# A change to a kernel

A Trainium2 kernel in raw Bass. Each change is traced through the code before it is run; then its result is given, and at the end why.

## The inputs

From the reference program:

~~~python
D_MODEL = 1024
BATCH = 1
SEQ = 1024
DEPTH = 2
DEC_BATCH = 8
DEC_SEQ = 8
PAST_LEN = 1024
PAGE_SIZE = 128
N_SB_LAYERS = (DEPTH + 1) // 2
N_RET_LAYERS = DEPTH // 2
H_A = 8
HD_A = 64
W_A = H_A * HD_A
SB_BIAS_INIT = -6.0
H_B = 4
DK_B = 128
DV_B = 128
F_B = H_B * DK_B
W_B = H_B * DV_B
H_C = 4
DK_C = 256
DV_C = 512
QK_C = H_C * DK_C
W_C = H_C * DV_C
W_EVEN_IN = 4 * W_A + 2 * F_B + 2 * W_B
W_EVEN_MIX = W_A + W_B
W_ODD_IN = 2 * QK_C + 2 * W_C
SPLITS_EVEN = (W_A, 2 * W_A, 3 * W_A, 4 * W_A, 4 * W_A + F_B, 4 * W_A + 2 * F_B, 4 * W_A + 2 * F_B + W_B)
SPLITS_ODD = (QK_C, 2 * QK_C, 2 * QK_C + W_C)
Q_BLOCK = 128
HGRN_CHUNK = 64
RET_CHUNK = 128
ROPE_BASE = 10000.0
NORM_EPS = 1e-6
kernel_name = 'stickbreak_hgrn2_retention_decoder_step'
_drawn_inputs = setup_inputs
def setup_inputs(seed: int = 0) -> dict:
    key = jax.random.key(seed)
    ks = jax.random.split(key, 17)
    f32 = jnp.float32
    n_pages = PAST_LEN // PAGE_SIZE
    n_used = DEC_BATCH * n_pages
    n_pool = (5 * n_used + 3) // 4
    nrm = jax.random.normal
    x_prompt = nrm(ks[0], (BATCH, SEQ, D_MODEL), f32)
    x_sample = nrm(ks[1], (DEC_BATCH, DEC_SEQ, D_MODEL), f32)
    cache_k = nrm(ks[2], (N_SB_LAYERS, n_pool, PAGE_SIZE, H_A, HD_A), f32)
    cache_v = nrm(ks[3], (N_SB_LAYERS, n_pool, PAGE_SIZE, H_A, HD_A), f32)
    page_table = jax.random.permutation(ks[4], n_pool)[:n_used].reshape(DEC_BATCH, n_pages).astype(jnp.int32)
    state_hgrn = 0.5 * nrm(ks[5], (N_SB_LAYERS, DEC_BATCH, H_B, DK_B, DV_B), f32)
    state_ret = 0.5 * nrm(ks[6], (N_RET_LAYERS, DEC_BATCH, H_C, DK_C, DV_C), f32)
    norm_g = 1.0 + 0.1 * nrm(ks[7], (DEPTH, D_MODEL), f32)
    w_in_even = nrm(ks[8], (N_SB_LAYERS, D_MODEL, W_EVEN_IN), f32) * D_MODEL ** -0.5
    w_out_even = nrm(ks[9], (N_SB_LAYERS, W_EVEN_MIX, D_MODEL), f32) * W_EVEN_MIX ** -0.5
    q_norm_g = 1.0 + 0.1 * nrm(ks[10], (N_SB_LAYERS, HD_A), f32)
    k_norm_g = 1.0 + 0.1 * nrm(ks[11], (N_SB_LAYERS, HD_A), f32)
    sb_logit_bias = SB_BIAS_INIT + 0.1 * nrm(ks[16], (N_SB_LAYERS, H_A), f32)
    hgrn_lower_bounds = 0.5 * nrm(ks[12], (N_SB_LAYERS + 1, F_B), f32)
    hgrn_out_norm_g = 1.0 + 0.1 * nrm(ks[13], (N_SB_LAYERS, DV_B), f32)
    w_in_odd = nrm(ks[14], (N_RET_LAYERS, D_MODEL, W_ODD_IN), f32) * D_MODEL ** -0.5
    w_out_odd = nrm(ks[15], (N_RET_LAYERS, W_C, D_MODEL), f32) * W_C ** -0.5
    return {'x_prompt': x_prompt, 'x_sample': x_sample, 'cache_k': cache_k, 'cache_v': cache_v,
            'page_table': page_table, 'state_hgrn': state_hgrn, 'state_ret': state_ret,
            'norm_g': norm_g, 'w_in_even': w_in_even, 'w_out_even': w_out_even,
            'q_norm_g': q_norm_g, 'k_norm_g': k_norm_g, 'sb_logit_bias': sb_logit_bias,
            'hgrn_lower_bounds': hgrn_lower_bounds,
            'hgrn_out_norm_g': hgrn_out_norm_g, 'w_in_odd': w_in_odd, 'w_out_odd': w_out_odd}
def setup_inputs(seed=0):
    import zlib
    import numpy as np
    out = dict(_drawn_inputs(seed))
    spreads = {}
    factors = {'q_norm_g': 64.0, 'sb_logit_bias': 64.0, 'cache_k': 8.0, 'cache_v': 8.0}
    for name, (base, spread) in spreads.items():
        noise = np.random.default_rng([zlib.crc32(name.encode()), seed]).standard_normal(out[name].shape)
        drawn = base * np.exp(spread * noise) if base else spread * noise
        out[name] = __import__('jax').numpy.asarray(drawn.astype(out[name].dtype))
    for name, factor in factors.items():
        out[name] = (out[name] * factor).astype(out[name].dtype)
    return out
~~~

## The kernel

This version passes the check below. Parts that the changes do not touch are left out, as marked.

~~~python
from contextlib import ExitStack, contextmanager
import numpy as np
import concourse.bass as bass
from concourse import mybir
F32 = mybir.dt.float32
F32R = mybir.dt.float32r
I32 = mybir.dt.int32
ACT = mybir.ActivationFunctionType
ALU = mybir.AluOpType
AX_X = mybir.AxisListType.X
P = 128
D = 1024
KD = D // P
TP = 1024
NS, LS = 8, 8
TS = NS * LS
T = TP + TS
NT = TP // P + 1
HA, DA = 8, 64
WA = HA * DA
HB, DB = 4, 128
WB = HB * DB
HC, DK, DV = 4, 256, 512
# ... lines 24 to 27 left out
W_ODD = 2 * HC * DK + 2 * WC
# ... lines 29 to 31 left out
WBLK = 256
GROUPS = [(0, 364), (364, 362), (726, 362)]
@contextmanager
def repeat(engine, n):
    if n == 1:
        yield 0
    else:
        with engine.Fori(0, n) as i:
            yield i
def load_exp_ln(nc):
    nc.scalar.add_instruction(mybir.InstLoadActFuncSet(
# ... lines 43 to 50 stand in the diff
    with nc.cleanup_on_exit(), ExitStack() as ctx:
        sb = lambda n, s, d=F32: ctx.enter_context(nc.sbuf_tensor(f"{tag}_{n}", s, d))
        sem = lambda n: nc.alloc_semaphore(f"{tag}_{n}")
        even = tag == "even"
        bank = [ctx.enter_context(nc.psum_tensor(f"{tag}_bank{i}", [P, 512], F32)) for i in range(NBANK)]
        turn = [ctx.enter_context(nc.psum_tensor(f"{tag}_turn{i}", [P, 4, P], F32)) for i in range(2)]
        h_hi = sb("h_hi", [P, KD, T], F32R)
        h_lo = sb("h_lo", [P, KD, T], F32R)
# ... lines 59 to 61 left out
        ssum = sb("ssum", [P, NT])
        std = sb("std", [P, NT])
        rstd = sb("rstd", [P, NT])
        gain = sb("gain", [P, KD])
        h_f = sb("h_f", [P, 2, 4, P])
# ... lines 67 to 83 stand in the diff
            sin = sb("sin", [P, T])
            rot = sb("rot", [P, 4, 364])
        const_in = sem("const_in")
        x_load = [sem("x_load0"), sem("x_load1")]
        sumsq_done, std_done, rstd_done, xn_done = sem("sumsq"), sem("std"), sem("rstd"), sem("xn")
        turned, gained, hi_done, lo_done = sem("turned"), sem("gained"), sem("hi"), sem("lo")
        raw_in = [sem("raw0"), sem("raw1")]
        w_hi_done, w_split, w_used = sem("w_hi"), sem("w_split"), sem("w_used")
        w_at_hand = sem("w_at_hand")
        full = sem("full")
        free = sem("free")
        staged = sem("staged")
        left_tm = [sem(f"left_tm{i}") for i in range(NSTAGE)]
        left_fm = [sem("left_fm0"), sem("left_fm1")]
        eps_set = sem("eps_set")
        head_sq_done, head_ss_done, head_std_done, head_rstd_done, head_n_done = (
            sem("hsq"), sem("hss"), sem("hstd"), sem("hrstd"), sem("hn"))
        NBLK = 2 * sum(n for _, n, _ in segments)
        NCONST = 16 * 4
# ... lines 103 to 116 stand in the diff
            sp.dma_start(gain[:], gain_dram, allow_slow_non_contiguous=True).then_inc(const_in, 16)
            if even:
                for i in range(2):
                    sp.dma_start(qk_gain[:, i, :], qk_gain_dram[i].to_broadcast([P, DA])).then_inc(const_in, 16)
            else:
                sp.dma_start(cos[:], consts["cos"]).then_inc(const_in, 16)
                sp.dma_start(sin[:], consts["sin"]).then_inc(const_in, 16)
            for t in range(NT):
                if t >= 2:
                    sp.wait_ge(xn_done, t - 1)
                sp.dma_start(x_in[0:rows_of(t), t % 2, :], x_of(t)).then_inc(x_load[t % 2], 16)
                if t in (1, 2):
                    sp.dma_start(raw[:, t - 1, :, :], w_rows[:, 4 * (t - 1):4 * t, 0:WBLK]).then_inc(raw_in[t - 1], 16)
            with sp.Fori(1, NBLK) as b:
                for half in range(2):
                    sp.wait_ge(w_split, 2 * b + half - 1)
                    sp.dma_start(raw[:, half, :, :],
# ... lines 134 to 151 stand in the diff
            def transpose_tile(t):
                r = rows_of(t)
                pe.wait_ge(xn_done, t + 1)
                for k in range(2):
                    if t >= 1:
                        pe.wait_ge(gained, 2 * t + k - 1)
                    for c in range(4):
# ... lines 159 to 220 stand in the diff
                act.sem_inc(left_tm[i], 16)
            for i in range(2):
                act.sem_inc(left_fm[i], 16)
            def cast_hi(t, k):
# ... lines 225 to 230 stand in the diff
                act.wait_ge(x_load[t % 2], 16 * (t // 2 + 1))
                nc.scalar.activation(square[0:r, :], x_in[0:r, t % 2, :], ACT.Square,
                                     accum_out=ssum[0:r, t:t + 1]).then_inc(sumsq_done, 1)
                act.wait_ge(sumsq_done, t + 1)
                nc.scalar.activation(std[0:r, t:t + 1], ssum[0:r, t:t + 1], ACT.Sqrt,
                                     bias=eps[0:r, :], scale=1.0 / D).then_inc(std_done, 1)
                if t >= 1:
                    cast_hi(t - 1, 0)
                    cast_hi(t - 1, 1)
# ... lines 240 to 290 stand in the diff
        def _(dve):
            nc.vector.memset(eps[:], EPS).then_inc(eps_set, 1)
            dve.sem_inc(head_ss_done, 2)
            dve.sem_inc(staged, 1)
            def gain_and_split(t):
                r = rows_of(t)
                for k in range(2):
# ... lines 298 to 301 left out
                    dve.tensor_tensor(h_f[:, k, :, 0:r], turn[k][:, :, 0:r],
                                      gain[:, 4 * k:4 * k + 4].unsqueeze(2).to_broadcast([P, 4, r]), ALU.mult).then_inc(gained, 1)
                for k in range(2):
                    hi = h_hi[:, 4 * k:4 * k + 4, t * P:t * P + r]
# ... lines 306 to 311 stand in the diff
                dve.wait_ge(std_done, t + 1)
                dve.reciprocal(rstd[0:r, t:t + 1], std[0:r, t:t + 1]).then_inc(rstd_done, 1)
                dve.wait_ge(rstd_done, t + 1)
                if t >= 2:
                    dve.wait_ge(turned, 2 * t - 2)
                dve.tensor_scalar(x_n[0:r, t % 2, :], x_in[0:r, t % 2, :], rstd[0:r, t:t + 1], None,
                                  ALU.mult).then_inc(xn_done, 1)
                if t >= 1:
                    gain_and_split(t - 1)
# ... lines 321 to 373 stand in the diff
        self.NU = 2 * NPAGE
        self.table = sb("page_table", [1, NS * NPAGE], I32)
        self.k = [sb(f"k_page{i}", [P, self.NU, WA]) for i in range(2)]
        self.v = [sb(f"v_page{i}", [P, self.NU, WA]) for i in range(2)]
# ... lines 378 to 398 left out
def attend_prompt(nc, q_tm, k_tm, v_tm, gate_fm, bias_dram, mix_fm, consts, pages):
    with nc.cleanup_on_exit(), ExitStack() as ctx:
        sb = lambda n, s, d=F32: ctx.enter_context(nc.sbuf_tensor(f"ap_{n}", s, d))
        sem = lambda n: nc.alloc_semaphore(f"ap_{n}")
        NQ = 512
# ... lines 404 to 415 left out
        biases = sb("biases", [P, HA])
        bias = sb("bias", [P, 2])
# ... lines 418 to 422 left out
        steps = [(e, half, kb, lo) for half, kb, lo in head_steps for e in range(2)]
        NSTEP = len(steps)
        opens = [kb == (7 if half else 3) for _, half, kb, _ in steps]
        closes = [kb == 0 for _, _, kb, _ in steps]
        run = [2 * (1 - half) + e for e, half, _, _ in steps]
# ... lines 428 to 438 left out
        NPAIR = HA // 2
# ... lines 440 to 445 left out
        def _(sp):
            for dst, name in ((ident, "ident"), (tri, "tri"), (mask, "mask")):
                sp.dma_start(dst[:], consts[name]).then_inc(const_in, 16)
            sp.dma_start(biases[:], bias_dram.to_broadcast([P, HA])).then_inc(const_in, 16)
            for p in range(NPAIR):
                cols = slice(p * P, p * P + P)
                sp.wait_ge(turned, 4 * p + 1)
                sp.dma_start(qk_in[:, 0, :, :], q_tiles[:, :, cols]).then_inc(qk_load, 16)
                sp.dma_start(qk_in[:, 1, :, :], k_tiles[:, :, cols]).then_inc(qk_load, 16)
                sp.wait_ge(v_held, p + 1)
                sp.dma_start(v_in[:], v_tiles[:, :, cols]).then_inc(v_load, 16)
                sp.wait_ge(mixed, 4 * p + 4)
                sp.wait_ge(mix_left, 16 * p + 16)
                sp.dma_start(gate[:], gate_fm[cols, 0:TP]).then_inc(gate_load, 16)
# ... lines 460 to 464 left out
        def _(pool):
            with pool.Fori(0, NPAIR) as p:
                for i in range(NSTEP):
# ... lines 468 to 470 left out
                    nc.gpsimd.tensor_tensor(k_lo[:, m, lo:NQ], carry[:, i % NC, lo:NQ], k_hi[:, m, lo:NQ].bitcast(F32),
                                            ALU.subtract).then_inc(carry_split, 1)
        @block.tensor
        def _(pe):
# ... lines 475 to 479 left out
            with pe.Fori(0, NPAIR) as p:
# ... lines 481 to 488 left out
                for i in range(0, NSTEP + PV, 2):
                    if i < NSTEP:
                        _, half, kb, lo = steps[i]
                        pe.wait_ge(w_done, NSTEP * p + i + 2)
                        keys, queries = slice(kb * P, kb * P + P), slice(half * NQ + lo, (half + 1) * NQ)
                        for j, (kk, qq) in enumerate(((qk_hi, qk_hi), (qk_hi, qk_lo), (qk_lo, qk_hi))):
                            for e in range(2):
                                rows = slice(DA * e, DA * e + DA)
                                mm = pe.matmul(z[(i + e) % NZ][:, lo:NQ], kk[rows, 1, keys], qq[rows, 0, queries],
                                               start=(j == 0), stop=(j == 2))
                                if j == 2 and kb < 4 * half:
                                    mm.then_inc(logits, 1)
                        if kb >= 4 * half:
# ... lines 502 to 504 left out
                    for j in range(i - LAG, i - LAG + 2):
                        if not 0 <= j < NSTEP:
                            continue
# ... lines 508 to 512 left out
                        if not opens[j]:
                            before = steps[j - 2][3]
                            for part in (k_hi, k_lo):
                                mm = pe.matmul(z[j % NZ][:, before:NQ], rest_r[:], part[:, (j - 2) % ND, before:NQ],
                                               start=False, stop=True, skip_group_check=True)
                        mm.then_inc(summed, 1)
                    for j in range(i - PV, i - PV + 2):
                        if not 0 <= j < NSTEP:
                            continue
                        e, half, kb, lo = steps[j]
                        rows = slice(DA * e, DA * e + DA)
# ... lines 524 to 529 left out
        def _(act):
# ... lines 531 to 533 left out
            nc.scalar.activation(tri_r[:], tri[:], ACT.Copy, scale=-1.0).then_inc(rounded, 1)
            nc.scalar.copy(ident_r[:], ident[:]).then_inc(rounded, 1)
            nc.scalar.copy(mask_r[:], mask[:]).then_inc(rounded, 1)
            with act.Fori(0, NPAIR) as p:
                for i in range(4):
# ... lines 539 to 541 left out
                    nc.scalar.activation(turned_to(qk_hi, i), turn[i], ACT.Copy, scale=DA ** -0.5 if i < 2 else 1.0).then_inc(turn_hi, 1)
                act.wait_ge(bias_held, p + 1)
                for i in range(NSTEP + LAG):
                    if i < NSTEP:
# ... lines 546 to 549 left out
                        nc.scalar.activation(at, at, ACT.Ln, bias=1.0).then_inc(soft_done, 1)
                    j = i - LAG
                    if j >= 0:
# ... lines 553 to 555 left out
                        nc.scalar.activation(w[:, j % 3, lo:NQ], z[j % NZ][:, lo:NQ], ACT.Exp,
                                             bias=bias[:, e:e + 1]).then_inc(w_done, 1)
                    j = i - 1
                    if 0 <= j < NSTEP:
# ... lines 560 to 562 left out
                        nc.scalar.copy(k_hi[:, j % ND, lo:NQ], carry[:, j % NC, lo:NQ]).then_inc(carry_hi, 1)
# ... lines 564 to 566 left out
        def _(dve):
# ... lines 568 to 572 left out
            dve.tensor_scalar(rest_r[:], tri[:], -1.0, None, ALU.add).then_inc(rounded, 1)
            with dve.Fori(0, NPAIR) as p:
# ... lines 575 to 578 left out
                dve.tensor_copy(bias[:], biases[:, bass.ds(2 * p, 2)]).then_inc(bias_held, 1)
                for i in range(4):
                    hi = turned_to(qk_hi, i).bitcast(F32)
                    dve.wait_ge(turn_hi, 4 * p + i + 1)
                    dve.scalar_tensor_tensor(turned_to(qk_lo, i), turn[i], DA ** -0.5 if i < 2 else 1.0, hi,
                                             ALU.mult, ALU.subtract).then_inc(turn_read, 1)
                dve.wait_ge(bias_held, p + 1)
                for i in range(NSTEP + PV):
                    if i < NSTEP:
# ... lines 588 to 590 left out
                        dve.tensor_scalar(soft[:, i % NK, lo:NQ], z[i % NZ][:, lo:NQ], bias[:, e:e + 1], CAP,
                                          ALU.add, ALU.min).then_inc(capped, 1)
                    j = i - 1
                    if 0 <= j < NSTEP:
# ... lines 595 to 597 left out
                        ins = dve.scalar_tensor_tensor(carry[:, j % NC, lo:NQ], z[j % NZ][:, lo:NQ], bias[:, e:e + 1],
                                                       soft[:, j % NK, lo:NQ], ALU.add, ALU.max).then_inc(drop_done, 1)
# ... lines 600 to 602 left out
                        else:
                            before = steps[j - 2][3]
                            dve.wait_ge(drop_done, NSTEP * p + j + 2)
                            dve.wait_ge(carry_done, NSTEP * p + j - 1)
                            dve.tensor_tensor(carry[:, j % NC, before:NQ], carry[:, (j - 2) % NC, before:NQ],
                                              carry[:, j % NC, before:NQ], ALU.add).then_inc(carry_done, 1)
                    j = i - PV
                    if j >= 0 and closes[j]:
                        e, half, _, _ = steps[j]
                        rows = slice(DA * e, DA * e + DA)
                        cols = slice(half * NQ, half * NQ + NQ)
# ... lines 614 to 617 left out
                        dve.tensor_tensor(gate[rows, cols], o[run[j] // 2][rows, :], gate[rows, cols], ALU.mult).then_inc(mixed, 1)
def attend_samples(nc, q_tm, k_tm, v_tm, gate_fm, bias_dram, mix_fm, consts, pages):
    with nc.cleanup_on_exit(), ExitStack() as ctx:
        sb = lambda n, s, d=F32: ctx.enter_context(nc.sbuf_tensor(f"as_{n}", s, d))
        sem = lambda n: nc.alloc_semaphore(f"as_{n}")
        ps = lambda n, s: ctx.enter_context(nc.psum_tensor(f"as_{n}", s, F32))
        HP = HA // 2
        ROWS, NU = HA * LS, 2 * NPAGE
# ... lines 626 to 633 left out
        biases, bias_row, bias = sb("biases", [1, HA]), sb("bias_row", [1, 2, HA, LS]), sb("bias", [P, 1])
# ... lines 635 to 683 left out
        def _(pool):
# ... lines 685 to 688 left out
            with pool.Fori(0, NTURN) as it:
                for i in range(2):
                    pool.wait_ge(new_logits, 2 * it + 1)
                    for s in range(2):
                        for e in range(2):
                            rows = slice(DA * e, DA * e + DA)
# ... lines 695 to 700 left out
        def _(pe):
# ... lines 702 to 740 left out
            def weighted(it, i):
                n = 2 * it + i
                pe.wait_ge(soft_step, 4 * n + 5)
                for half in range(2):
                    pe.wait_ge(held_d if half else held_a, (NU + 2) * it + NU + i + 1)
                    for c in range(4):
                        g = 4 * half + c
                        mm = pe.transpose(turn[half][:, c, :], w[:, g * P:g * P + P], ident[:])
# ... lines 749 to 757 left out
                halves = [slice(s * ROWS, s * ROWS + ROWS) for s in range(2)]
# ... lines 759 to 771 left out
            with pe.Fori(0, NTURN) as it:
# ... lines 773 to 777 left out
        in_turn = lambda i, half: 2 * NU + 4 * i + half
        @block.scalar
        def _(act):
# ... lines 781 to 783 left out
            for i, dst in enumerate((qT, kT_new)):
                act.wait_ge(new_turned, i + 1)
                nc.scalar.activation(dst[:], turn[i][:, :, 0:TS], ACT.Copy, scale=DA ** -0.5 if i == 0 else 1.0).then_inc(new_held, 1)
# ... lines 787 to 813 left out
            with act.Fori(0, NTURN) as it:
                parts = iter(())
                for i in range(2):
# ... lines 817 to 821 left out
                    parts = softplus(it, i)
# ... lines 823 to 829 left out
        def _(dve):
# ... lines 831 to 840 left out
            def sums(it, i):
# ... lines 842 to 863 left out
                for j in range(2):
                    cols = slice(512 * j, 512 * j + 512)
# ... lines 866 to 873 left out
            def finish(it, i):
# ... lines 875 to 878 left out
                cols = bass.ds(n * 2 * LS, 2 * LS)
                dve.tensor_tensor(mix[:, :, cols], small[:, 0:HP * 2 * LS].rearrange("p (c t) -> p c t", c=HP), gate[:, :, cols],
                                  ALU.mult).then_inc(small_read, 1)
            with dve.Fori(0, NTURN) as it:
                parts = iter(())
                for i in range(2):
# ... lines 885 to 891 left out
                    parts = sums(it, i)
# ... lines 893 to 899 left out
def hgrn(nc, q_fm, f_fm, v_tm, gate_fm, bounds, out_gain, state_in, state_prompt, state_samples, mix_fm, consts):
    with nc.cleanup_on_exit(), ExitStack() as ctx:
        sb = lambda n, s, d=F32: ctx.enter_context(nc.sbuf_tensor(f"hg_{n}", s, d))
        two = lambda n, s: [sb(f"{n}{i}", s) for i in range(2)]
        sem = lambda n: nc.alloc_semaphore(f"hg_{n}")
        ps = lambda n, s: ctx.enter_context(nc.psum_tensor(f"hg_{n}", s, F32))
        NL, NCH, NG = 7, TP // P, 2
        NSLOT = NL + 2
        NX = 4
# ... lines 909 to 918 left out
        gain, eps = sb("gain", [P, 1]), sb("eps", [P, 1])
# ... lines 920 to 1006 left out
        def _(pool):
            def scores_slot(h, l):
# ... lines 1009 to 1016 left out
                if l < NL:
                    n = NL * h + l
                    if n >= NX:
                        before, level = divmod(n - NX, NL)
# ... lines 1021 to 1042 left out
        def _(act):
# ... lines 1044 to 1074 left out
            def squares(h, g):
                src, _, tok = outputs_of(g)
# ... lines 1077 to 1080 left out
            def scales(h, g):
                _, ss, tok = outputs_of(g)
# ... lines 1083 to 1117 left out
        def _(dve):
# ... lines 1119 to 1174 left out
            def finish(h, g):
                src, _, tok = outputs_of(g)
# ... lines 1177 to 1227 left out
        def _(pe):
            pe.wait_ge(const_in, NCONST)
            def scores_slot(h, l):
# ... lines 1231 to 1239 left out
                for c in range(NCH):
                    tok = slice(c * P, c * P + P)
# ... lines 1242 to 1318 left out
def project_out(nc, tag, mix_fm, weight, x_of, y_of):
    with nc.cleanup_on_exit(), ExitStack() as ctx:
        sb = lambda n, s, d=F32: ctx.enter_context(nc.sbuf_tensor(f"{tag}_{n}", s, d))
        sem = lambda n: nc.alloc_semaphore(f"{tag}_{n}")
        K, NH = weight.shape[0] // P, D // 512
        NRAW = 4
        bank = [[ctx.enter_context(nc.psum_tensor(f"{tag}_bank{s}{n}", [P, 512], F32)) for n in range(NH)] for s in range(2)]
        raw = sb("raw", [P, NRAW, D])
        w_hi, w_lo = sb("w_hi", [P, K, D], F32R), sb("w_lo", [P, K, D], F32R)
# ... lines 1328 to 1330 left out
        raw_in = [sem(f"raw{i}") for i in range(NRAW)]
# ... lines 1332 to 1334 left out
        full, added = sem("full"), sem("added")
        block = ctx.enter_context(nc.Block())
        w_rows = weight.rearrange("(c p) n -> p c n", p=P)
# ... lines 1338 to 1388 left out
            def product(t, slot, r):
                pe.wait_ge(m_split, t + 1)
                pe.wait_ge(added, t - 1)
                for c in range(K):
                    mm = chunk(slot, c, r)
                mm.then_inc(full, 1)
# ... lines 1395 to 1458 left out
        sb = lambda n, s, d=F32: ctx.enter_context(nc.sbuf_tensor(f"rt_{n}", s, d))
# ... lines 1460 to 1477 left out
        eps = sb("eps", [P, 1])
# ... lines 1479 to 1593 left out
            def product(out, m, v, more=False):
                for j, (a, b) in enumerate(((m[0], v[0]), (m[0], v[1]), (m[1], v[0]))):
                    mm = pe.matmul(out, a, b, start=(j == 0), stop=(j == 2 and not more))
                return mm
# ... lines 1598 to 1799 left out
    row = np.arange(P)
# ... lines 1801 to 1858 left out
    def head_fm(x, first=0):
# ... lines 1860 to 1887 left out
~~~

## The check

Each version is built for the chip and then run in the instruction-level simulator with its race detector on. The run must end, and the outputs must be finite and agree with the reference within bounds. A version can fail by a data race, a semaphore race, a deadlock, NaN or inf, wrong values, a read of memory that it has not written, or a refusal by the build. The simulator fills memory that was never written with NaN and refuses most reads of bytes that still belong to an earlier tile.

## Change 1, to the kernel above

~~~diff
--- before.py
+++ after.py
@@ -43,8 +43,10 @@
         name=nc.get_next_instruction_name(), engine=mybir.EngineType.Activation, ins=[], outs=[], act_func_set_id=6))
 def rows_of(t):
     return P if t < NT - 1 else TS
-UNITS = {"norm": 2 * NT, "copy": 2 * NT, "silu_tm": 2 * NT, "silu": 12, "plain": 12, "rotary": 12}
+UNITS = {"norm": NT, "copy": NT, "silu_tm": NT, "silu": 12, "plain": 12, "rotary": 12}
 BY_VECTOR = ("norm", "copy", "rotary")
+BY_TOKEN = ("norm", "copy", "silu_tm")
+NSLOT = 4
 NBANK = 6
 NSTAGE = 3
 def project_in(nc, tag, x_of, gain_dram, weight, segments, consts, qk_gain_dram=None):
@@ -67,17 +69,17 @@
         ident = sb("ident", [P, P])
         eps = sb("eps", [P, 1])
         raw = sb("raw", [P, 2, KD // 2, WBLK])
-        w_hi = sb("w_hi", [P, 2, KD, WBLK], F32R)
-        w_lo = sb("w_lo", [P, 2, KD, WBLK], F32R)
-        stage_tm = sb("stage_tm", [P, NSTAGE, WBLK])
+        w_hi = sb("w_hi", [P, NSLOT, KD, WBLK], F32R)
+        w_lo = sb("w_lo", [P, NSLOT, KD, WBLK], F32R)
+        stage_tm = sb("stage_tm", [P, NSTAGE, 2 * WBLK])
         if even:
             stage_fm = sb("stage_fm", [P, 2, T])
             qk_gain = sb("qk_gain", [P, 2, DA])
-            head_sq = sb("head_sq", [P, 2, WBLK])
-            head_ss = sb("head_ss", [P, 2, 4])
-            head_std = sb("head_std", [P, 2, 4])
-            head_rstd = sb("head_rstd", [P, 2, 4])
-            head_n = sb("head_n", [P, 2, WBLK])
+            head_sq = sb("head_sq", [P, 2, 2 * WBLK])
+            head_ss = sb("head_ss", [P, 2, HA])
+            head_std = sb("head_std", [P, 2, HA])
+            head_rstd = sb("head_rstd", [P, 2, HA])
+            head_n = sb("head_n", [P, 2, 2 * WBLK])
         else:
             stage_rot = sb("stage_rot", [P, 2, 2, T])
             cos = sb("cos", [P, T])
@@ -103,14 +105,23 @@
         w_rows = weight.rearrange("(c p) n -> p c n", p=P)
         block = ctx.enter_context(nc.Block())
         def starts():
-            at = dict(unit=0, tm=0, fm=0, norm=0, staged=0)
+            at = dict(pair=0, unit=0, tm=0, fm=0, norm=0, staged=0)
             for kind, n, place in segments:
                 yield kind, n, place, dict(at)
+                at["pair"] += n
                 at["unit"] += n * UNITS[kind]
-                at["tm"] += n * UNITS[kind] * (kind in ("norm", "copy", "silu_tm"))
+                at["tm"] += n * UNITS[kind] * (kind in BY_TOKEN)
                 at["fm"] += {"silu": 4, "plain": 4, "rotary": 2}.get(kind, 0) * n
                 at["norm"] += n * UNITS[kind] * (kind == "norm")
                 at["staged"] += {"norm": UNITS[kind], "rotary": 12}.get(kind, 0) * n
+        @contextmanager
+        def two_by_two(engine, n):
+            assert n == 1 or n % 2 == 0
+            if n <= 2:
+                yield [(i, i) for i in range(n)]
+            else:
+                with engine.Fori(0, n // 2) as i:
+                    yield [(2 * i + sub, sub) for sub in range(2)]
         @block.sync
         def _(sp):
             sp.dma_start(ident[:], consts["ident"]).then_inc(const_in, 16)
@@ -134,18 +145,19 @@
                                  w_rows[:, half * 4:half * 4 + 4, bass.ds(b * WBLK, WBLK)]).then_inc(raw_in[half], 16)
         @block.gpsimd
         def _(pool):
-            pool.sem_inc(w_used, 1)
-            with pool.Fori(0, NBLK // 2) as pair:
-                for slot in range(2):
-                    pool.wait_ge(w_used, 2 * pair + slot + 1)
+            pool.sem_inc(w_used, 2)
+            with pool.Fori(0, NBLK // NSLOT) as turn_of_slots:
+                for slot in range(NSLOT):
+                    if slot % 2 == 0:
+                        pool.wait_ge(w_used, 2 * turn_of_slots + slot // 2 + 2)
                     for half in range(2):
                         r = raw[:, half, :, :]
                         hi = w_hi[:, slot, half * 4:half * 4 + 4, :]
                         lo = w_lo[:, slot, half * 4:half * 4 + 4, :]
-                        pool.wait_ge(raw_in[half], 32 * pair + 16 * slot + 16)
+                        pool.wait_ge(raw_in[half], 16 * NSLOT * turn_of_slots + 16 * slot + 16)
                         pool.sem_inc(w_at_hand, 1)
                         nc.gpsimd.tensor_copy(hi, r).then_inc(w_hi_done, 1)
-                        pool.wait_ge(w_hi_done, 4 * pair + 2 * slot + half + 1)
+                        pool.wait_ge(w_hi_done, 2 * NSLOT * turn_of_slots + 2 * slot + half + 1)
                         nc.gpsimd.tensor_tensor(lo, r, hi.bitcast(F32), ALU.subtract).then_inc(w_split, 1)
         @block.tensor
         def _(pe):
@@ -159,62 +171,69 @@
                         mm = pe.transpose(turn[k][:, c, 0:r], x_n[0:r, t % 2, (4 * k + c) * P:(4 * k + c + 1) * P],
                                           ident[0:r, 0:r])
                     mm.then_inc(turned, 1)
-            def product(out, pairs, opens_block):
+            def product(out, pairs, opens_pair):
                 for j, (stationary, moving) in enumerate(pairs):
                     mm = pe.matmul(out, stationary, moving, start=(j == 0), stop=(j == len(pairs) - 1))
-                    if j == 0 and opens_block:
+                    if j == 0 and opens_pair:
                         mm.then_inc(w_used, 1)
                 return mm.then_inc(full, 1)
             def parts(h, w):
                 return ((h[0], w[0]), (h[0], w[1]), (h[1], w[0]))
             def tiles_of(kind, j):
-                if kind in ("norm", "copy", "silu_tm"):
+                if kind in BY_TOKEN:
                     return j + 1
                 g0, gn = GROUPS[j // 2 if kind == "rotary" else j % 3]
                 return -(-(g0 + gn) // P)
-            def unit(kind, at, it, s, j):
-                u = s * (UNITS[kind] // 2) + j
+            def unit(kind, at, it, sub, u):
                 pe.wait_ge(free, it * UNITS[kind] + (at["unit"] + u + 1))
-                if kind in ("norm", "copy", "silu_tm"):
-                    tok = slice(j * P, j * P + rows_of(j))
-                    out = bank[u % NBANK][0:rows_of(j), 0:WBLK]
+                of = bank[(at["unit"] + sub * UNITS[kind] + u) % NBANK]
+                pair = (at["pair"] + sub) % 2
+                if kind in BY_TOKEN:
+                    tok = slice(u * P, u * P + rows_of(u))
+                    out = of[0:rows_of(u), :].rearrange("t (s n) -> t s n", s=2)
+                    ws = slice(2 * pair, 2 * pair + 2)
                     ops = [(h, w) for c in range(KD)
-                           for h, w in parts((h_hi[:, c, tok], h_lo[:, c, tok]), (w_hi[:, s, c, :], w_lo[:, s, c, :]))]
+                           for h, w in parts((h_hi[:, c, tok], h_lo[:, c, tok]), (w_hi[:, ws, c, :], w_lo[:, ws, c, :]))]
                 else:
+                    s, j = divmod(u, 6)
                     g, f = (j // 2, j % 2) if kind == "rotary" else (j % 3, j // 3)
                     g0, gn = GROUPS[g]
-                    out = bank[u % NBANK][:, 0:gn]
+                    out = of[:, 0:gn]
                     cols = slice(f * P, f * P + P)
                     ops = [(w, h) for c in range(KD)
                            for h, w in parts((h_hi[:, c, g0:g0 + gn], h_lo[:, c, g0:g0 + gn]),
-                                             (w_hi[:, s, c, cols], w_lo[:, s, c, cols]))]
-                product(out, ops, j == 0)
+                                             (w_hi[:, 2 * pair + s, c, cols], w_lo[:, 2 * pair + s, c, cols]))]
+                product(out, ops, u == 0)
             pe.sem_inc(free, NBANK)
             pe.wait_ge(const_in, NCONST)
             first, first_n, _, first_at = next(starts())
             assert first_n == 1
             early = 0
+            early_units = UNITS[first] if first in BY_TOKEN else UNITS[first] // 2
             for t in range(NT):
                 transpose_tile(t)
-                while early < min(NBANK, UNITS[first] // 2) and tiles_of(first, early) <= t - 1:
+                while early < min(NBANK, early_units) and tiles_of(first, early) <= t - 1:
                     if early == 0:
-                        pe.wait_ge(w_split, 2)
+                        pe.wait_ge(w_split, 4 if first in BY_TOKEN else 2)
                     pe.wait_ge(lo_done, 2 * tiles_of(first, early))
                     unit(first, first_at, 0, 0, early)
                     early += 1
             pe.wait_ge(lo_done, 2 * NT)
-            pairs_before, was_by_vector = 0, True
+            was_by_vector = True
             for kind, n, _, at in starts():
                 if (kind in BY_VECTOR) != was_by_vector:
                     pe.wait_ge(free, at["unit"] + NBANK)
                 was_by_vector = kind in BY_VECTOR
-                with repeat(pe, n) as it:
-                    for s in range(2):
-                        pe.wait_ge(w_split, 4 * it + 4 * pairs_before + 2 * s + 2)
-                        for j in range(UNITS[kind] // 2):
-                            if pairs_before or s or j >= early:
-                                unit(kind, at, it, s, j)
-                pairs_before += n
+                with two_by_two(pe, n) as pairs:
+                    for it, sub in pairs:
+                        for u in range(UNITS[kind]):
+                            if kind in BY_TOKEN:
+                                if u == 0:
+                                    pe.wait_ge(w_split, 4 * it + 4 * at["pair"] + 4)
+                            elif u % 6 == 0:
+                                pe.wait_ge(w_split, 4 * it + 4 * at["pair"] + 2 * (u // 6) + 2)
+                            if at["pair"] or sub or u >= early:
+                                unit(kind, at, it, sub, u)
         @block.scalar
         def _(act):
             for i in range(NSTAGE):
@@ -225,6 +244,51 @@
                 r = rows_of(t)
                 act.wait_ge(gained, 2 * t + k + 1)
                 nc.scalar.copy(h_hi[:, 4 * k:4 * k + 4, t * P:t * P + r], h_f[:, k, :, 0:r]).then_inc(hi_done, 1)
+            def act_unit(kind, place, at, it, sub, u):
+                j = u % 6
+                r = rows_of(u) if kind in BY_TOKEN else P
+                src = bank[(at["unit"] + sub * UNITS[kind] + u) % NBANK]
+                this = it * UNITS[kind] + (at["unit"] + u + 1)
+                slot = u % NSTAGE
+                slot_left = it * (32 * UNITS[kind] // NSTAGE) + 32 * ((at["tm"] + u) // NSTAGE) + 16
+                if kind == "norm":
+                    nth = it * UNITS[kind] + (at["norm"] + u + 1)
+                    two = (at["norm"] + u) % 2
+                    act.wait_ge(full, this)
+                    act.wait_ge(head_ss_done, nth)
+                    nc.scalar.activation(head_sq[0:r, two, :], src[0:r, :], ACT.Square).then_inc(head_sq_done, 1)
+                    act.wait_ge(head_ss_done, nth + 2)
+                    nc.scalar.activation(head_std[0:r, two, :], head_ss[0:r, two, :], ACT.Sqrt,
+                                         bias=eps[0:r, :], scale=1.0 / DA).then_inc(head_std_done, 1)
+                    act.wait_ge(staged, it * UNITS[kind] + (at["staged"] + u + 1) + 1)
+                elif kind == "copy":
+                    act.wait_ge(free, this + NBANK)
+                elif kind == "silu_tm":
+                    act.wait_ge(full, this)
+                    act.wait_ge(left_tm[slot], slot_left)
+                    nc.scalar.activation(stage_tm[0:r, slot, :], src[0:r, :], ACT.Silu).then_inc(free, 1)
+                    act.wait_ge(free, this + NBANK)
+                if kind in BY_TOKEN:
+                    for s in range(2):
+                        act.dma_start(place(u, it * 2 * WBLK + s * WBLK),
+                                      stage_tm[0:r, slot, s * WBLK:(s + 1) * WBLK]).then_inc(left_tm[slot], 16)
+                s = u // 6
+                if kind in ("silu", "plain"):
+                    f, g = j // 3, j % 3
+                    row = 2 * s + f
+                    slot = row % 2
+                    g0, gn = GROUPS[g]
+                    act.wait_ge(full, this)
+                    if g == 0:
+                        act.wait_ge(left_fm[slot], it * 32 + 16 * ((at["fm"] + row) // 2) + 16)
+                    nc.scalar.activation(stage_fm[:, slot, g0:g0 + gn], src[:, 0:gn],
+                                         ACT.Silu if kind == "silu" else ACT.Copy).then_inc(free, 1)
+                    if g == 2:
+                        act.wait_ge(free, this + NBANK)
+                        act.dma_start(place(it * 4 + row), stage_fm[:, slot, :]).then_inc(left_fm[slot], 16)
+                if kind == "rotary" and j == 5:
+                    act.wait_ge(staged, it * 12 + (at["staged"] + 6 * s + 6) + 1)
+                    act.dma_start(place(it * 2 + s), stage_rot[:, s, :, :]).then_inc(left_fm[s], 16)
             act.wait_ge(eps_set, 1)
             for t in range(NT):
                 r = rows_of(t)
@@ -240,51 +304,14 @@
             cast_hi(NT - 1, 0)
             cast_hi(NT - 1, 1)
             for kind, n, place, at in starts():
-                with repeat(act, n) as it:
-                    for u in range(UNITS[kind]):
-                        s, j = divmod(u, UNITS[kind] // 2)
-                        r = rows_of(j) if kind in ("norm", "copy", "silu_tm") else P
-                        src = bank[u % NBANK]
-                        this = it * UNITS[kind] + (at["unit"] + u + 1)
-                        slot = u % NSTAGE
-                        if kind == "norm":
-                            nth = it * UNITS[kind] + (at["norm"] + u + 1)
-                            act.wait_ge(full, this)
-                            act.wait_ge(head_ss_done, nth)
-                            nc.scalar.activation(head_sq[0:r, u % 2, :], src[0:r, 0:WBLK], ACT.Square).then_inc(head_sq_done, 1)
-                            act.wait_ge(head_ss_done, nth + 2)
-                            nc.scalar.activation(head_std[0:r, u % 2, :], head_ss[0:r, u % 2, :], ACT.Sqrt,
-                                                 bias=eps[0:r, :], scale=1.0 / DA).then_inc(head_std_done, 1)
-                            act.wait_ge(staged, it * UNITS[kind] + (at["staged"] + u + 1) + 1)
-                        elif kind == "copy":
-                            act.wait_ge(free, this + NBANK)
-                        elif kind == "silu_tm":
-                            act.wait_ge(full, this)
-                            act.wait_ge(left_tm[slot], it * (16 * UNITS[kind] // NSTAGE) + 16 * ((at["tm"] + u) // NSTAGE) + 16)
-                            nc.scalar.activation(stage_tm[0:r, slot, :], src[0:r, 0:WBLK], ACT.Silu).then_inc(free, 1)
-                            act.wait_ge(free, this + NBANK)
-                        if kind in ("norm", "copy", "silu_tm"):
-                            act.dma_start(place(j, it * 2 * WBLK + s * WBLK), stage_tm[0:r, slot, :]).then_inc(left_tm[slot], 16)
-                        if kind in ("silu", "plain"):
-                            f, g = j // 3, j % 3
-                            row = 2 * s + f
-                            slot = row % 2
-                            g0, gn = GROUPS[g]
-                            act.wait_ge(full, this)
-                            if g == 0:
-                                act.wait_ge(left_fm[slot], it * 32 + 16 * ((at["fm"] + row) // 2) + 16)
-                            nc.scalar.activation(stage_fm[:, slot, g0:g0 + gn], src[:, 0:gn],
-                                                 ACT.Silu if kind == "silu" else ACT.Copy).then_inc(free, 1)
-                            if g == 2:
-                                act.wait_ge(free, this + NBANK)
-                                act.dma_start(place(it * 4 + row), stage_fm[:, slot, :]).then_inc(left_fm[slot], 16)
-                        if kind == "rotary" and j == 5:
-                            act.wait_ge(staged, it * 12 + (at["staged"] + 6 * s + 6) + 1)
-                            act.dma_start(place(it * 2 + s), stage_rot[:, s, :, :]).then_inc(left_fm[s], 16)
-            tm = sum(n * UNITS[k] for k, n, _ in segments if k in ("norm", "copy", "silu_tm"))
+                with two_by_two(act, n) as pairs:
+                    for it, sub in pairs:
+                        for u in range(UNITS[kind]):
+                            act_unit(kind, place, at, it, sub, u)
+            tm = sum(n * UNITS[k] for k, n, _ in segments if k in BY_TOKEN)
             fm = sum(n * {"silu": 4, "plain": 4, "rotary": 2}.get(k, 0) for k, n, _ in segments)
             for i in range(NSTAGE):
-                act.wait_ge(left_tm[i], 16 * (tm // NSTAGE) + 16)
+                act.wait_ge(left_tm[i], 32 * (tm // NSTAGE) + 16)
             for i in range(2):
                 act.wait_ge(left_fm[i], 16 * (fm // 2) + 16)
         @block.vector
@@ -306,6 +333,49 @@
                     dve.wait_ge(hi_done, 2 * t + k + 1)
                     dve.tensor_tensor(h_lo[:, 4 * k:4 * k + 4, t * P:t * P + r], h_f[:, k, :, 0:r],
                                       hi.bitcast(F32), ALU.subtract).then_inc(lo_done, 1)
+            heads = lambda x: x.rearrange("p (h d) -> p h d", d=DA)
+            def dve_unit(kind, at, it, sub, u, norm_segments):
+                s, j = divmod(u, 6)
+                r = rows_of(u) if kind in BY_TOKEN else P
+                src = bank[(at["unit"] + sub * UNITS[kind] + u) % NBANK]
+                this = it * UNITS[kind] + (at["unit"] + u + 1)
+                slot = u % NSTAGE
+                slot_left = it * (32 * UNITS[kind] // NSTAGE) + 32 * ((at["tm"] + u) // NSTAGE) + 16
+                if kind == "norm":
+                    nth = it * UNITS[kind] + (at["norm"] + u + 1)
+                    two = (at["norm"] + u) % 2
+                    dve.wait_ge(head_sq_done, nth)
+                    dve.tensor_reduce(head_ss[0:r, two, :], heads(head_sq[0:r, two, :]), AX_X, ALU.add).then_inc(head_ss_done, 1)
+                    dve.wait_ge(head_std_done, nth)
+                    dve.reciprocal(head_rstd[0:r, two, :], head_std[0:r, two, :]).then_inc(head_rstd_done, 1)
+                    dve.wait_ge(head_rstd_done, nth)
+                    dve.tensor_tensor(heads(head_n[0:r, two, :]), heads(src[0:r, :]),
+                                      head_rstd[0:r, two, :].unsqueeze(2).to_broadcast([r, HA, DA]), ALU.mult).then_inc(free, 1)
+                    dve.wait_ge(free, this + NBANK)
+                    dve.wait_ge(left_tm[slot], slot_left)
+                    dve.tensor_tensor(heads(stage_tm[0:r, slot, :]), heads(head_n[0:r, two, :]),
+                                      qk_gain[0:r, norm_segments, :].unsqueeze(1).to_broadcast([r, HA, DA]), ALU.mult).then_inc(staged, 1)
+                elif kind == "copy":
+                    dve.wait_ge(full, this)
+                    dve.wait_ge(left_tm[slot], slot_left)
+                    dve.tensor_copy(stage_tm[0:r, slot, :], src[0:r, :]).then_inc(free, 1)
+                elif j % 2 == 1:
+                    g0, gn = GROUPS[j // 2]
+                    scale = 1.0 if at["fm"] < HC else DK ** -0.5
+                    c, sn = cos[:, g0:g0 + gn], sin[:, g0:g0 + gn]
+                    x1, x2 = bank[(at["unit"] + sub * UNITS[kind] + u - 1) % NBANK][:, 0:gn], src[:, 0:gn]
+                    before = it * 12 + (at["staged"] + 6 * s + (j // 2) * 2)
+                    dve.wait_ge(full, this)
+                    dve.wait_ge(staged, before + 1)
+                    dve.scalar_tensor_tensor(rot[:, 0, 0:gn], x1, scale, c, ALU.mult, ALU.mult)
+                    dve.scalar_tensor_tensor(rot[:, 1, 0:gn], x1, scale, sn, ALU.mult, ALU.mult).then_inc(free, 1)
+                    dve.scalar_tensor_tensor(rot[:, 2, 0:gn], x2, scale, sn, ALU.mult, ALU.mult)
+                    dve.scalar_tensor_tensor(rot[:, 3, 0:gn], x2, scale, c, ALU.mult, ALU.mult).then_inc(free, 1)
+                    dve.wait_ge(free, this + NBANK)
+                    if j == 1:
+                        dve.wait_ge(left_fm[s], it * 16 + 16 * (at["fm"] // 2) + 16)
+                    dve.tensor_tensor(stage_rot[:, s, 0, g0:g0 + gn], rot[:, 0, 0:gn], rot[:, 2, 0:gn], ALU.subtract).then_inc(staged, 1)
+                    dve.tensor_tensor(stage_rot[:, s, 1, g0:g0 + gn], rot[:, 3, 0:gn], rot[:, 1, 0:gn], ALU.add).then_inc(staged, 1)
             dve.wait_ge(const_in, NCONST)
             for t in range(NT):
                 r = rows_of(t)
@@ -321,53 +391,12 @@
             gain_and_split(NT - 1)
             norm_segments = 0
             for kind, n, _, at in starts():
-                if kind in ("silu", "silu_tm", "plain"):
-                    continue
-                with repeat(dve, n) as it:
-                    for u in range(UNITS[kind]):
-                        s, j = divmod(u, UNITS[kind] // 2)
-                        r = rows_of(j) if kind != "rotary" else P
-                        src = bank[u % NBANK]
-                        this = it * UNITS[kind] + (at["unit"] + u + 1)
-                        slot = u % NSTAGE
-                        slot_left = it * (16 * UNITS[kind] // NSTAGE) + 16 * ((at["tm"] + u) // NSTAGE) + 16
-                        if kind == "norm":
-                            nth = it * UNITS[kind] + (at["norm"] + u + 1)
-                            heads = lambda x: x.rearrange("p (h d) -> p h d", d=DA)
-                            dve.wait_ge(head_sq_done, nth)
-                            dve.tensor_reduce(head_ss[0:r, u % 2, :], heads(head_sq[0:r, u % 2, :]), AX_X, ALU.add).then_inc(head_ss_done, 1)
-                            dve.wait_ge(head_std_done, nth)
-                            dve.reciprocal(head_rstd[0:r, u % 2, :], head_std[0:r, u % 2, :]).then_inc(head_rstd_done, 1)
-                            dve.wait_ge(head_rstd_done, nth)
-                            dve.tensor_tensor(heads(head_n[0:r, u % 2, :]), heads(src[0:r, 0:WBLK]),
-                                              head_rstd[0:r, u % 2, :].unsqueeze(2).to_broadcast([r, 4, DA]), ALU.mult).then_inc(free, 1)
-                            dve.wait_ge(free, this + NBANK)
-                            dve.wait_ge(left_tm[slot], slot_left)
-                            dve.tensor_tensor(heads(stage_tm[0:r, slot, :]), heads(head_n[0:r, u % 2, :]),
-                                              qk_gain[0:r, norm_segments, :].unsqueeze(1).to_broadcast([r, 4, DA]), ALU.mult).then_inc(staged, 1)
-                        elif kind == "copy":
-                            dve.wait_ge(full, this)
-                            dve.wait_ge(left_tm[slot], slot_left)
-                            dve.tensor_copy(stage_tm[0:r, slot, :], src[0:r, 0:WBLK]).then_inc(free, 1)
-                        elif j % 2 == 1:
-                            g0, gn = GROUPS[j // 2]
-                            scale = 1.0 if at["unit"] < HC * DK // (2 * WBLK) * UNITS[kind] else DK ** -0.5
-                            c, sn = cos[:, g0:g0 + gn], sin[:, g0:g0 + gn]
-                            x1, x2 = bank[(u - 1) % NBANK][:, 0:gn], src[:, 0:gn]
-                            before = it * 12 + (at["staged"] + 6 * s + (j // 2) * 2)
-                            dve.wait_ge(full, this)
-                            dve.wait_ge(staged, before + 1)
-                            dve.scalar_tensor_tensor(rot[:, 0, 0:gn], x1, scale, c, ALU.mult, ALU.mult)
-                            dve.scalar_tensor_tensor(rot[:, 1, 0:gn], x1, scale, sn, ALU.mult, ALU.mult).then_inc(free, 1)
-                            dve.scalar_tensor_tensor(rot[:, 2, 0:gn], x2, scale, sn, ALU.mult, ALU.mult)
-                            dve.scalar_tensor_tensor(rot[:, 3, 0:gn], x2, scale, c, ALU.mult, ALU.mult).then_inc(free, 1)
-                            dve.wait_ge(free, this + NBANK)
-                            if j == 1:
-                                dve.wait_ge(left_fm[s], it * 16 + 16 * (at["fm"] // 2) + 16)
-                            dve.tensor_tensor(stage_rot[:, s, 0, g0:g0 + gn], rot[:, 0, 0:gn], rot[:, 2, 0:gn], ALU.subtract).then_inc(staged, 1)
-                            dve.tensor_tensor(stage_rot[:, s, 1, g0:g0 + gn], rot[:, 3, 0:gn], rot[:, 1, 0:gn], ALU.add).then_inc(staged, 1)
-                if kind == "norm":
-                    norm_segments += 1
+                if kind in BY_VECTOR:
+                    with two_by_two(dve, n) as pairs:
+                        for it, sub in pairs:
+                            for u in range(UNITS[kind]):
+                                dve_unit(kind, at, it, sub, u, norm_segments)
+                norm_segments += kind == "norm"
 class Pages:
     def __init__(self, nc, ctx, cache_k, cache_v, page_table):
         sb = lambda n, s, d=F32: ctx.enter_context(nc.sbuf_tensor(n, s, d))
~~~

### Trace

1. The hunks in order.
   - Constants: `UNITS` of the token kinds drops from `2 * NT` to `NT`; `BY_TOKEN` and `NSLOT = 4` are new.
   - Buffers: `w_hi`/`w_lo` go from 2 to 4 slots; `stage_tm`, `head_sq` and `head_n` double in width; `head_ss`, `head_std` and `head_rstd` go from 4 to 8 columns.
   - `starts()` gains `pair`; `two_by_two` replaces `repeat`.
   - Pool: weight split in turns of four slots; `w_used` is counted per pair, with initial value 2.
   - PE: token units use a whole bank (512 columns), bank index `(at["unit"] + sub * UNITS[kind] + u) % NBANK`; the early units wait `w_split` 4 for token kinds; the main loop waits per pair for token kinds.
   - Scalar: `act_unit`, two DMAs per staged token unit, `left_tm` counted by 32.
   - Vector: `dve_unit`, same arithmetic over 8 heads; the rotary scale is chosen by `at["fm"]`.

2. Space. `w_hi` plus `w_lo` grow from 32768 to 65536 bytes per partition and `stage_tm` from 3072 to 6144. For the odd layer the larger printed buffers add up as follows: `h_hi`/`h_lo` 69632, `h_f` 4096, `ident` 512, `raw` 8192, weights 65536, `stage_tm` 6144, `stage_rot` 17408, `cos`+`sin` 8704, `rot` 5824. That is 186048. Lines 59 to 61 (`x_in`, `x_n`, `square` by their uses, about 20480 at two, two and one slots) are left out. The estimate is about 206.5 KB against the roughly 208 KiB (212992) that the Trainium skill's SBUF page gives as usable. The total cannot be formed exactly, but nothing printed shows an overflow.

3. Are the new matmul operands legal? `out` is `[r, 2, 256]` fp32, 2048 bytes, exactly one bank. The moving operand `w_hi[:, ws, c, :]` is `[128, 2, 256]`, 512 columns. The Trainium skill's TensorE page allows 512 moving columns and one bank of output, so the shapes are legal.

4. Bank rotation. With `n > 2` a trip covers two pairs: 18 token units or 24 others, both multiples of 6, so `sub` alone fixes the bank. With `n <= 2`, `it == sub`. For `at["unit"] = 9`, u = 0, the bank is 3, and PE, Scalar and Vector compute the same expression. This agrees.

5. Can a weight slot be overwritten while it is read? Pair p waits `w_used >= p + 2`, from `2 * turn_of_slots + slot // 2 + 2`. The initial value is 2, so p pairs must have been opened. Pair p overwrites the slots of pair p-2. The first matmul of pair p-1 comes after all those of p-2, and matmuls complete in program order according to the Trainium skill. Pair 2 waits 4, that is pairs 0 and 1 opened. `product(out, ops, u == 0)` gives exactly one increment per pair, which closes this.

6. `left_tm`. It starts at 16; each use of a slot adds 32. With 9 units per pair and 3 slots there are 3 uses per slot per pair, so 96 per `it`, equal to `32 * 9 // 3`. Unit u = 3 waits 32 + 16 = 48, the full count of everything issued on that slot. The final wait `32 * (tm // NSTAGE) + 16` matches too.

7. Now the early units of PE. Which block must be split before the first one? The code says `pe.wait_ge(w_split, 4 if first in BY_TOKEN else 2)`. Each block gives two `w_split` increments (one per half), so 4 means blocks 0 and 1 both loaded and split. Previously 2 was enough: block 0.

8. Which kind is first in the even layer? The segment list is left out. The weight blocks are consumed in column order and columns 0 to 511 are q (`SPLITS_EVEN`), which takes the `norm` path with `qk_gain[:, 0, :]`. `norm` is in `BY_TOKEN`, so the wait is 4.

9. When does SP load block 1? In `for t in range(NT)` only `if t in (1, 2)` loads raw, and both loads take columns `0:WBLK`, the two halves of block 0. Block 1 comes from `sp.Fori(1, NBLK)`, after the whole loop over t. That loop contains `sp.wait_ge(xn_done, t - 1)`, so SP leaves it only after `xn_done >= 7` at t = 8.

10. PE by hand. t = 0: `tiles_of("norm", 0) = 1 <= -1` is false. t = 1: `1 <= 0` is false. t = 2: the three tiles are transposed, `turned = 6`, `1 <= 1` is true, `early == 0`, and PE waits `w_split >= 4`. PE issues nothing more until then.

11. Vector by hand. `if t >= 2: dve.wait_ge(turned, 2 * t - 2)`: t = 2 needs 2, t = 3 needs 4, t = 4 needs 6, and all can be met. After t = 4, `xn_done = 5`. The call `gain_and_split(3)` would use tile 3's transpose (its waits are in lines 298 to 301, left out). Even without it, t = 5 needs `turned >= 8`, while PE has made 6. So `xn_done` stays at 5.

12. SP by hand. t = 6 waits `xn_done >= 5`: met. t = 7 waits `xn_done >= 6`: not met. SP never reaches `Fori(1, NBLK)`, so raw holds only block 0.

13. Pool by hand. Slot 0 waits `w_used >= 2`, met by its own `sem_inc`; both halves are split, so `w_split = 2`. Slot 1 has no `w_used` wait, but `raw_in[0] >= 32` is needed, and only 16 has been posted. Pool stops.

14. Could any other increment bring `w_split` to 4? Its only printed increment is on Pool's subtract, one per half. Could another queue raise `turned`? Only PE's transposes do. The cycle is closed: PE waits for Pool's block 1, Pool for SP's load, SP for `xn_done` 6, Vector for `turned` 8, PE. No schedule avoids it, since each wait lies in program order on its engine.

15. Did the former code have the cycle? Its wait was `w_split >= 2`, met by block 0 alone, so PE went on to the transposes. The odd layer starts with a rotary segment by its columns, still waits 2, and is unaffected.

16. Remaining places, briefly. `free` still counts one per unit, and the switch of its incrementing engine is still guarded by `at["unit"] + NBANK`. The `two` index alternates over `at["norm"] + u`. The rotary scale `at["fm"] < HC` picks the first 4 rows of heads for q. None of these shows an earlier fault.

17. Weighing: the four-engine cycle of steps 7 to 14 is certain and is met in the first layer's prologue, before any output. The space margin of step 2 is the only doubt that could come earlier, and it seems to hold. The forecast is a deadlock.

Verdict before the run: it deadlocks (chance of passing: 3 in 100).

### Result

The version deadlocked.

~~~text
DeadlockException: Deadlock detected!
simulate(): machine quiescent with 18 timeline(s) still parked — deadlock:
  core 0 I-133: parked on SemWait { wait: SyncWait { sync_type: semaphore, id: 111, ant_name: Some("even_raw0"), wait_mode: sem_ge_reg, wait_value: None, wait_reg: Some("Pool_tmp_130") }, receive_overhead_ns: 8 }
  core 0 I-220: parked on SemWait { wait: SyncWait { sync_type: semaphore, id: 114, ant_name: Some("even_w_split"), wait_mode: sem_ge_imm, wait_value: Some(4), wait_reg: None }, receive_overhead_ns: 12 }
  core 0 I-2448: parked on SemWait { wait: SyncWait { sync_type: semaphore, id: 108, ant_name: Some("even_gained"), wait_mode: sem_ge_imm, wait_value: Some(7), wait_reg: None }, receive_overhead_ns: 8 }
[cut]
~~~

## Trying a fix

Step 14's cycle: PE is parked on `even_w_split` at 4, Pool on `even_raw0`, Scalar on `even_gained` at 7, tile 3's first cast; the rest is cut. A whole-bank unit needs both blocks, so SP must load block 1 inside its tile loop; the wait stays.

~~~diff
--- before.py
+++ after.py
@@ -139,5 +139,8 @@
                 if t in (1, 2):
                     sp.dma_start(raw[:, t - 1, :, :], w_rows[:, 4 * (t - 1):4 * t, 0:WBLK]).then_inc(raw_in[t - 1], 16)
-            with sp.Fori(1, NBLK) as b:
+                if t in (3, 4):
+                    sp.wait_ge(w_split, t - 2)
+                    sp.dma_start(raw[:, t - 3, :, :], w_rows[:, 4 * (t - 3):4 * (t - 2), WBLK:2 * WBLK]).then_inc(raw_in[t - 3], 16)
+            with sp.Fori(2, NBLK) as b:
                 for half in range(2):
                     sp.wait_ge(w_split, 2 * b + half - 1)
~~~

SP reaches t = 4 with `xn_done` 3, which needs no transpose beyond those made before PE's wait. Its waits for `w_split` 1 and 2 need only block 0, so Pool can reach 4. Each raw half is overwritten only after its split, and the loop from block 2 keeps all counts and adds no space. The likely risk is a second fault behind the deadlock, in the new bank rotation or the left-out waits. Chance of passing: 85 in 100.

The patched version passed the check.

The pass shows that loading block 1 inside the tile loop removes the deadlock; the patched version was not run on a chip. The "must" above is too strong, since block 1 can stay behind the loop if PE's wait for it comes after PE's last transpose. The patch cures the fault and keeps whole-bank units and early work. In exchange, SP's loads of `x_in` now queue behind Pool's splits of block 0: tile 4's behind the first split, and those of later tiles behind both. Another place to mend, delaying PE's early units until after the tile loop, would give up that early work.

## Why change 1 failed

The deciding rule is in the code: a wait must not need work that another queue issues only after a wait of its own that depends on what the first queue does after its wait. Here PE's wait for block 1 needed a load behind SP's tile loop, and that loop needed transposes behind PE's wait. Before the change PE's early units needed block 0 alone, whose two loads SP issues at t = 1 and t = 2, so the same SP order was harmless. A chip would hang too (not run): the Trainium skill's page on hangs names unsatisfiable semaphore waits as a usual cause.

The trace in hindsight. The forecast was right, and for the right cause. Steps 9 to 13 decided it, and recounted, their numbers hold. One detail, in step 14, is off.

Step 8 inferred the first kind from the column splits, since the segment list is left out; the printed value 4 shows that it is one of the token kinds, and the wait depends on nothing more. Step 11 left open whether Vector already stops in `gain_and_split(3)`, whose waits are left out; the scalar engine's park shows that tile 3 never got through it. So Vector never reached the wait for `turned` 8 that step 14 names; it stops earlier, with tile 3's transpose missing all the same, and the cycle stands.

Step 2's space sum was partial; the version reached the simulator, so the build found room. Step 16 found no other fault in the remaining places, and the pass of the patched version bears that out for the check.

To carry over. When a change makes a consumer wait for two blocks where one sufficed, check that the loads of the second are not queued behind a wait that depends on what the consumer does after its own wait. A wait on what the consumer has already done is harmless. Run the prologue of every queue with semaphore values to tell the two apart.
